# A change to a kernel

A Trainium2 kernel in raw Bass. Each change is traced through the code before it is run; then its result is given, and at the end why.

## The inputs

From the reference program:

~~~python
D_MODEL = 1024
BATCH = 1
SEQ = 512
DEPTH = 2
DEC_BATCH = 8
DEC_SEQ = 1
PAST_LEN = 2048
PAGE_SIZE = 128
D_SSM = D_MODEL // 2
SSM_GROUP = 16
N_GROUPS = D_SSM // SSM_GROUP
SSM_N = 64
N_HEADS = 8
HEAD_DIM = 64
D_ATT = N_HEADS * HEAD_DIM
IDX_HEADS = 8
IDX_DIM = 64
INDEX_TOPK = 256
Q_BLOCK = 32
IDX_SCALE = IDX_DIM ** -0.5 * IDX_HEADS ** -0.5
ATT_SCALE = HEAD_DIM ** -0.5
D_FF = 2816
EPS = 1e-6
IN_WIDTHS = (D_SSM, D_ATT, D_ATT, D_ATT, IDX_HEADS * IDX_DIM, IDX_DIM, IDX_HEADS, D_MODEL, D_MODEL)
IN_WIDTH = sum(IN_WIDTHS)
kernel_name = "hybrid_s5_dsa_macaron_decode_step"
_gather_rows = jax.vmap(lambda rows, ids: rows[ids])
~~~

The reference program's inputs, by name, type and shape:

~~~text
x_prompt: float32 [1, 512, 1024]
x_sample: float32 [8, 1, 1024]
cache_k: float32 [2, 160, 128, 8, 64]
cache_v: float32 [2, 160, 128, 8, 64]
cache_idx_k: float32 [2, 160, 128, 64]
state_ssm_re: float32 [2, 8, 32, 64]
state_ssm_im: float32 [2, 8, 32, 64]
page_table: int32 [8, 16]
c_prompt: float32 [1, 1024]
c_sample: float32 [8, 1024]
mod_w: float32 [2, 1024, 9216]
mod_b: float32 [2, 9216]
norm_pre: float32 [2, 3, 1024]
norm_post: float32 [2, 3, 1024]
ffn1_in: float32 [2, 1024, 5632]
ffn1_out: float32 [2, 2816, 1024]
w_in: float32 [2, 1024, 4680]
ssm_log_dt: float32 [2, 32]
ssm_a_re: float32 [2, 32, 64]
ssm_a_im: float32 [2, 32, 64]
ssm_b_re: float32 [2, 32, 64, 16]
ssm_b_im: float32 [2, 32, 64, 16]
ssm_c_re: float32 [2, 32, 16, 64]
ssm_c_im: float32 [2, 32, 16, 64]
ssm_d: float32 [2, 512]
glu_w: float32 [2, 512, 1024]
glu_v: float32 [2, 512, 1024]
w_branch_attn: float32 [2, 512, 1024]
w_out: float32 [2, 1024, 1024]
ffn2_in: float32 [2, 1024, 5632]
ffn2_out: float32 [2, 2816, 1024]
~~~

## The kernel

This version passes the check below. Parts that the changes do not touch are left out, as marked.

~~~python
import concourse.bass as bass
import concourse.mybir as mybir
import numpy as np
FP32 = mybir.dt.float32
FP32R = mybir.dt.float32r
BF16 = mybir.dt.bfloat16
I32 = mybir.dt.int32
ALU = mybir.AluOpType
ACT = mybir.ActivationFunctionType
AX = mybir.AxisListType
P = 128
EPS = 1e-6
# ... lines 13 to 17 left out
        self.eng, self.sem, self.n, self.off = eng, sem, 0, None
# ... lines 19 to 22 left out
    def wait(self, back=0):
        self.eng.wait_ge(self.sem, self.n - back if self.off is None else self.off + (self.n - back))
    def step(self, ins):
        self(ins)
        self.wait()
# ... lines 28 to 39 left out
class Chunk:
    def __init__(self, base, shift, elems, in_place=False):
        self.slot, self.shift, self.elems, self.base, self.in_place = base % 4, shift, elems, base, in_place
    def number(self, plus=0):
        return self.base + plus if self.shift is None else self.shift + (self.base + plus)
# ... lines 45 to 47 left out
def build(nc, io, dims):
    (L, T, DEC, DM, DFF, DSSM, GC, NG, NS, H, HD, IH, IDX, PAST, PAGE, NPHYS, TOPK_P, TOPK_S) = dims
    KD = DM // P
    TOK = T + DEC
    HALF = TOK // 2
    TT = T // P
# ... lines 54 to 56 left out
    NPG = PAST // PAGE
    GP = NG // 2
    DA = H * HD
    HPAD = TOK
    W_U, W_Q, W_V, W_QI = 0, DSSM, DSSM + 2 * DA, DSSM + 3 * DA
    W_KI = W_QI + IH * IDX
    KIW = IDX + IH
    W_GA = W_KI + KIW
    LC = 4
# ... lines 66 to 92 left out
    def chunk(name, j, i=0, stride=0):
        base = phases[name][0] + j
        if type(i) is int:
            base += i * stride
            return Chunk(base, None, sizes[base], in_place(base)) if base < CHUNKS else None
        return Chunk(base, i * stride, sizes[base], in_place(base))
    def sb(name, shape, dt=FP32):
        return nc.alloc_sbuf_tensor(name, shape, dt)
    x_at = (nc.sbuf_base + 31) // 32 * 32
    if x_at > nc.sbuf_base:
        nc.alloc_sbuf_tensor("align", [P, x_at - nc.sbuf_base], mybir.dt.uint8)
    xT = sb("xT", [P, KD, TOK])
    h_at = (nc.sbuf_base + 31) // 32 * 32
    h_hi = nc.alloc_sbuf_tensor("h_hi", [P, KD, HPAD], FP32R)
    l_at = (nc.sbuf_base + 31) // 32 * 32
    h_lo = nc.alloc_sbuf_tensor("h_lo", [P, KD, HPAD], FP32R)
# ... lines 109 to 113 left out
    ident = sb("ident", [P, P])
    ones = sb("ones", [P, P])
    sel18 = sb("sel18", [2 * NC, NC])
    samesample = sb("samesample", [P, P])
    before = sb("before", [P, P])
# ... lines 119 to 134 left out
    iota_f = sb("iota_f", [P, P])
# ... lines 136 to 157 left out
    v_s = mr("v_s", [KIW, DA])
# ... lines 159 to 162 left out
    kout_at = mr.at
# ... lines 164 to 171 left out
    def over(name, shape, at, dt=FP32):
        return nc.alloc_sbuf_tensor_at(name, shape, dt, offset=at)
# ... lines 174 to 196 left out
    NCH = T // LC
# ... lines 198 to 213 left out
    pw = raw("pw", [P, 9, 2, GP])
    ssm_at = mix.at
    mt = mix("mt", [P, 4, T])
    ecos = over("ecos", [P, 2, GP, NCH // 2], ssm_at)
    bx_at = mix.at
    BX = mix("BX", [P, 2, 4, LC, 2 * GC])
# ... lines 220 to 238 left out
    mix.at = kk_at + LC * 2 * GC * 4 * 2
# ... lines 240 to 249 left out
    S = mix("S", [P, PAGE + 1])
# ... lines 251 to 259 left out
    E = over("E", [P, 2, GP, NCH], x_at)
# ... lines 261 to 266 left out
    BXl = over("BXl", [P, 2, 4, 2 * GC], kiout_at)
# ... lines 268 to 278 left out
    vb = tail("vb", [P, 2, 2 * DEC])
    nsel8 = tail("nsel8", [P, DEC])
    assert tail.at <= ca_at
    tail.at = ca_at
    vP = tail("vP", [P, TT, DA])
    rv_at = tail.at
    rv = tail("rv", [P, PAGE, 4 * DEC], BF16)
    eq_at = tail.at
    eq = tail("eq", [P, PAGE + 1])
    gt = over("gt", [P, PAGE + 1], fin_at)
    sl = over("sl", [P, PAGE + 1], counting_at)
    kv0_at = rv_at + 2 * T * 4
# ... lines 291 to 294 left out
    bias_at = ar.at
    bias = ar("bias", [P, TT, T])
    score_at = ar.at
    score = ar("score", [P, 2, T])
    rl_at = ar.at
    rl = ar("rl", [P, 2, T])
    A = over("A", [P, 3, PAGE, 2], pT_at)
    OH = 8
    oh = [over(f"oh{i}", [P, PAGE // OH, P], l_at + i * (PAGE // OH * P * 2), BF16) for i in range(2)]
    index_beside = {14: (0, 1), 15: (2, 3, 4), 16: (5, 6, 7), 17: (8, 9, 10), 18: (11, 12), 19: (13, 14, 15),
                    20: (16, 17), 21: (18, 19), 22: (20, 21), 23: (22, 23)}
# ... lines 306 to 319 stand in the diff
    Ex = ay("Ex", [P, DEC, 2, H])
    b64 = ay("b64", [P, 6, DEC * H])
    of_head = ay("of_head", [DEC * H, H])
    of_sample = ay("of_sample", [DEC * H, DEC])
    dg64 = ay("dg64", [DEC * H, DEC * H])
    m64 = ay("m64", [DEC * H, 1])
    nl = ay("nl", [DEC, H])
    dgr = ay("dgr", [P, 2, P])
# ... lines 328 to 335 stand in the diff
    sems = {}
    def sem(name):
        if name not in sems:
            sems[name] = nc.alloc_semaphore(name)
        return sems[name]
    with nc.Block() as block:
        consts_ready, rows_in = sem("consts_ready"), sem("rows_in")
        pool_own, dve_own0 = sem("pool_own"), sem("dve_own0")
        x_turned, c_silued, c_turned = sem("x_turned"), sem("c_silued"), sem("c_turned")
        x_copied = sem("x_copied")
# ... lines 346 to 353 left out
        def _(pool):
# ... lines 355 to 373 left out
            wide = spread[:].rearrange("p (b g) -> p b g", g=NPG)
# ... lines 375 to 425 left out
    hi_done, lo_done, chunk_used = sem("hi_done"), sem("lo_done"), sem("chunk_used")
    ev_a, ev_d = sem("ev_a"), sem("ev_d")
    act_own, dve_own = sem("act_own"), sem("dve_own")
# ... lines 429 to 438 left out
    kout_sent = [sem(f"kout_sent{q}") for q in range(2)]
    (out_done, kout_ready, rows_out, turned, ssm_in, states_out, att_s_ready) = (
        sem(n) for n in ("out_done", "kout_ready", "rows_out", "turned", "ssm_in", "states_out",
                         "att_s_ready"))
    (dt_ready, angles_asked, mag_ready, sin_ready, raw_turned, h0_ready, cx_ready, bx_ready, c_turned2,
     b_turned, bt_ready, ct_ready, bu_ready, m_ready, w_ready, p_ready, c_done, yv_ready, y_hi_ready,
     snew_ready, ys_done, st_turned) = (sem(n) for n in (
# ... lines 446 to 448 left out
    (powers_ready, ca_ready, kk_done, t4_copied, t4_ready, s_ready, fin_ready, y_lo_ready, zeros_ready, pool_step) = (
        sem(n) for n in ("powers_ready", "ca_ready", "kk_done", "t4_copied", "t4_ready", "s_ready", "fin_ready",
                         "y_lo_ready", "zeros_ready", "pool_step"))
    SSM_IN = 16 * 9
    bl_ready = sem("bl_ready")
    q_held, qb_in = sem("q_held"), [sem(f"qb_in{q}") for q in range(2)]
    fill_done, glu_used = sem("fill_done"), sem("glu_used")
    sig_ready, part_ready = sem("sig_ready"), sem("part_ready")
    x_spilled, x_back, states_sent = sem("x_spilled"), sem("x_back"), sem("states_sent")
# ... lines 458 to 464 stand in the diff
     mixf_ready, mx_hi_ready, mx_lo_ready) = (sem(n) for n in (
         "page_rows_ready", "pages_in", "smp_ready", "first_scored", "kt_turned", "kt_ready", "sc_done", "sc_used",
         "cnt_ready", "tot_ready", "lanes_ready", "lanes_summed", "rv_ready", "oh_ready", "oh_used",
         "gi_ready", "kg_used", "vg_used", "nl_ready", "nl_spread", "mx_ready", "mx_turned", "mx_spread",
         "sm_ready", "es_done", "es_ready", "es_summed", "pall_ready", "att_s_hi", "mixf_ready", "mx_hi_ready",
         "mx_lo_ready"))
    dgr_ready = sem("dgr_ready")
    w_turned, nk_used = sem("w_turned"), sem("nk_used")
    mod_added, exd_zeroed, heads_masked, att_s_done = (sem(n) for n in ("mod_added", "exd_zeroed", "heads_masked", "att_s_done"))
    ranks_ready, distances_ready = sem("ranks_ready"), sem("distances_ready")
# ... lines 475 to 486 left out
    def layer(l):
        lds = bass.ds(l, 1)
# ... lines 489 to 497 stand in the diff
                def load(ch, parts):
                    if in_place(ch.base - 4 if ch.shift is None else ch.base):
                        sp.wait_ge(chunk_used, ch.number(-3))
                    elif ch.shift is not None or ch.base >= 4:
                        sp.wait_ge(lo_done, ch.number(-3))
# ... lines 503 to 566 left out
                def glu_pair(m):
                    glu_load(2 * m)
                    glu_load(2 * m + 1)
# ... lines 570 to 595 left out
                def query(b):
                    if b >= 2:
                        sp.wait_ge(kg_used, b - 1)
                    sp.dma_start(qb[:, b % 2, :], q_hold[b:b + 1, :].partition_broadcast(P)).then_inc(qb_in[b % 2], 16)
                glu_pair(2)
                sp.wait_ge(rl_used, (TT - 1) * IH)
                sp.wait_ge(q_held, 16)
                query(0)
                query(1)
                glu_pair(3)
                glu_pair(4)
# ... lines 607 to 618 stand in the diff
                    branch(m)
                sp.wait_ge(out_done, 16 * 5)
                sp.wait_ge(states_sent, 16 * 4)
                for q in kout_sent:
# ... lines 623 to 631 left out
            def _(act):
                own = Chain(act, act_own)
                def split(ch):
                    if ch is None:
                        return
                    act.wait_ge(stage_full[ch.slot], ch.arrivals())
                    if ch.shift is not None or ch.base >= 4:
                        act.wait_ge(chunk_used, ch.number(-3))
                    nc.scalar.activation(w_hi[:, ch.slot, 0:ch.elems], stage[:, ch.slot, 0:ch.elems], ACT.Copy)\
                        .then_inc(hi_done, 1)
# ... lines 642 to 646 left out
                def square(src, n, shift=0):
# ... lines 648 to 850 left out
                for u in range(8):
# ... lines 852 to 854 left out
                    act.wait_ge(chunk_used, chunk('qk', u).number(1))
# ... lines 856 to 858 left out
                def key_rows(t):
                    act.wait_ge(turned, t + 1)
                    if t >= 2:
                        act.wait_ge(kout_sent[t % 2], 16 * (t // 2))
                    nc.scalar.activation(kout[:, t % 2, :], PS[:, 0, t % 2, :], ACT.Copy).then_inc(kout_ready, 1)
# ... lines 864 to 866 left out
                split(chunk('v', 3))
# ... lines 868 to 885 stand in the diff
                NU = TT * H
                def exps(n):
# ... lines 888 to 891 left out
                    nc.scalar.activation(ex[:, n % 2, 0:nk], lg[:, n % 2, 0:nk], ACT.Exp, bias=att1[:, 1, n:n + 1],
                                         accum_out=att1[:, 2, n:n + 1]).then_inc(ex_ready, 1)
                def turned_out(n):
# ... lines 895 to 898 left out
                    nc.scalar.activation(pT[:, n % 2, 0:nk], PS[:, 1, n % 2, 0:nk], ACT.Copy).then_inc(pt_ready, 1)
                def attended(t):
                    act.wait_ge(pv_done, (t + 1) * H)
                    nc.scalar.activation(h_hi[:, 4:8, t * P:(t + 1) * P], PS[:, 2, 0, :].rearrange("p (f q) -> p f q", f=4),
                                         ACT.Copy).then_inc(att_hi, 1)
                def half_tanh(f):
                    if f % 4 == 1:
                        act.wait_ge(fill_done, (f + 3) // 2)
                    else:
                        act.wait_ge(chunk_used, chunk('glu', f // 2).number(1))
# ... lines 909 to 915 stand in the diff
                    if n % 4 == 1:
# ... lines 917 to 922 left out
                        attended(n // H - 1)
# ... lines 924 to 936 stand in the diff
                    act.wait_ge(mixf_ready, m + 1)
                    nc.scalar.activation(mx_hi[:, m:m + 1, :], sq[:, m % 2:m % 2 + 1, :], ACT.Copy).then_inc(mx_hi_ready, 1)
                def out_tiles(i):
                    for u in range(4):
                        split(chunk('wo', u + 2, i, 4))
                        n = 8 * 3 + u
                        act.wait_ge(chunk_used, chunk('wo', u, i, 4).number(1))
# ... lines 944 to 955 left out
            def _(pe):
                def mm(out, lhsT, rhs, start=True, stop=True):
                    return nc.tensor.matmul(out, lhsT, rhs, start=start, stop=stop)
# ... lines 959 to 1079 left out
                def turn(out, in_, size, p0=0):
                    return nc.tensor.transpose(out, in_, ident[p0:p0 + size, p0:p0 + size])
# ... lines 1082 to 1334 left out
                def fill(f):
# ... lines 1336 to 1344 left out
                    pe.wait_ge(lo_done, ch.number(1))
                    for k in range(KD // 2):
                        for w, x in ((w_hi, y_hi), (w_hi, y_lo), (lows(ch), y_hi)):
# ... lines 1348 to 1353 stand in the diff
                logits(1)
                for n in range(len(units_)):
                    if n + 2 < len(units_):
                        logits(n + 2)
                    if n == 0:
                        pe.wait_ge(ev_a, evicts_a['glu'])
                    turn_scaled(n)
                    if n:
# ... lines 1362 to 1368 stand in the diff
                values(len(units_) - 1)
# ... lines 1370 to 1395 stand in the diff
                    if v >= 4:
                        pe.wait_ge(ev_d, evicts_d['br'] + v - 3)
                    tile(v % 4, [(chunk('br', v), 0, KD // 2, P)], (h_hi, h_lo), first=KD // 2)
                evicted('wo')
                pe.wait_ge(mx_lo_ready, KD)
                with pe.Fori(0, 2) as i:
                    for u in range(4):
                        pe.wait_ge(ev_a, i * 4 + (evicts_a['wo'] + u - 3))
# ... lines 1404 to 1410 left out
            def _(dve):
                own = Chain(dve, dve_own)
                def split(ch):
                    if ch is None:
                        return
                    dve.wait_ge(hi_done, ch.number(1))
                    nc.vector.tensor_tensor(lows(ch)[:, ch.slot, 0:ch.elems], stage[:, ch.slot, 0:ch.elems],
                                            w_hi[:, ch.slot, 0:ch.elems].bitcast(FP32), ALU.subtract).then_inc(lo_done, 1)
# ... lines 1419 to 1560 left out
                def tt(o, a, b, op):
                    own.step(nc.vector.tensor_tensor(o, a, b, op))
# ... lines 1563 to 1567 left out
                eye8 = ident[0:DEC, 0:DEC].unsqueeze(2).to_broadcast([DEC, DEC, IH])
# ... lines 1569 to 1679 left out
                levels = 7
                def rotations(first, end):
                    for q in range(first, end):
                        n = 1 << q
                        cn, sn = (pw[:, 2 + q, r].unsqueeze(2).to_broadcast([P, GP, n]) for r in range(2))
                        c0, s0 = E[:, 0, :, 0:n], E[:, 1, :, 0:n]
                        x1, x2 = ecos[:, 0, :, 0:n], ecos[:, 1, :, 0:n]
                        own(nc.vector.tensor_tensor(x1, c0, cn, ALU.mult))
                        tt(x2, s0, sn, ALU.mult)
                        tt(E[:, 0, :, n:2 * n], x1, x2, ALU.subtract)
# ... lines 1690 to 1695 stand in the diff
                    tt(V(16), V(14), V(15), ALU.add)
                    own.step(nc.vector.reciprocal(V(17), V(16)))
                    stt(V(18), V(12), -1.0, V(0), ALU.add, ALU.mult)
                    tt(V(19), V(13), V(1), ALU.mult)
                    tt(V(18), V(18), V(19), ALU.add)
                    tt(V(20), V(18), V(17), ALU.mult)
                    tt(V(21), V(13), V(0), ALU.mult)
                    stt(V(22), V(12), -1.0, V(1), ALU.add, ALU.mult)
                    tt(V(21), V(21), V(22), ALU.subtract)
                    tt(V(23), V(21), V(17), ALU.mult)
                    zr, zi = (V(q).unsqueeze(2).to_broadcast([P, GP, GC]) for q in (20, 23))
                    for r, (x, y, op) in enumerate(((0, 1, ALU.subtract), (1, 0, ALU.add))):
                        own(nc.vector.tensor_tensor(bbt[:, 0], braw[:, x], zr, ALU.mult))
                        tt(bbt[:, 1], braw[:, y], zi, ALU.mult)
                        tt(bb[:, r], bbt[:, 0], bbt[:, 1], op)
                halves_of_states = ((slice(0, NS), slice(0, GC)), (slice(NS, P), slice(GC, 2 * GC)))
                def powered_inputs(t, r):
                    at = slice(4 * t, 4 * t + 4)
                    if t and r == 0:
                        dve.wait_ge(b_turned, 2 * t)
                    br, bi = (bb[:, q, at, :].unsqueeze(2).to_broadcast([P, 4, LC - 1, GC]) for q in range(2))
                    pr, pi = (apr[:, q, at, :].unsqueeze(3).to_broadcast([P, 4, LC - 1, GC]) for q in range(2))
                    (x, y, op), (z, w, _) = (((br, pr, ALU.subtract), (bi, pi, None)), ((br, pi, ALU.add), (bi, pr, None)))[r]
                    own(nc.vector.tensor_tensor(btmp[:, 0], x, y, ALU.mult))
                    own.step(nc.vector.tensor_tensor(btmp[:, 1], z, w, ALU.mult))
                    for rows, ch in halves_of_states:
                        own(nc.vector.tensor_tensor(BX[rows, r, :, 0:LC - 1, ch], btmp[rows, 0], btmp[rows, 1], op))
                        last = nc.vector.tensor_copy(BX[rows, r, :, LC - 1, ch], bb[rows, r, at, :])
                        if rows.start == 0 or r == 0:
                            own(last)
                    if r == 0:
                        own.wait()
                    else:
                        last.then_inc(bx_ready, 1)
                def plain_inputs(t):
                    if t:
                        dve.wait_ge(kk_done, t)
                    for rows, ch in halves_of_states:
                        own(nc.vector.tensor_copy(BXl[rows, :, :, ch], bb[rows, :, 4 * t:4 * t + 4, :]))
                    own.wait()
                    dve.sem_inc(bl_ready, 1)
# ... lines 1737 to 1776 left out
                for u in range(4):
# ... lines 1778 to 1780 left out
                    if u == 2:
                        poles()
                        dve.wait_ge(x_spilled, 16)
                        own(nc.vector.memset(E[:, 0, :, 0:1], 1.0))
                        own.step(nc.vector.memset(E[:, 1, :, 0:1], 0.0))
                        rotations(0, 2)
# ... lines 1787 to 1811 stand in the diff
                dve.sem_inc(zeros_ready, 1)
# ... lines 1813 to 1832 left out
                for g in range(16):
                    t = g // 4
# ... lines 1835 to 1845 stand in the diff
                        own(nc.vector.tensor_scalar(wT[:].rearrange("p t h -> p (t h)"), PS[:, 3, 1, 404:404 + TT * IH], IDX_SCALE, None, ALU.mult))
                    selection_step(g)
# ... lines 1848 to 1857 stand in the diff
                        plain_inputs(t + 1)
                def sample_states():
                    dve.wait_ge(bu_ready, 4)
                    ar_, ai_ = (V(q).unsqueeze(1).to_broadcast([P, DEC, GP]) for q in (12, 13))
                    h0r, h0i = (h0T[:, r].rearrange("p (b g) -> p b g", g=GP) for r in range(2))
                    x1, x2 = (stmp[:, r].rearrange("p (b g) -> p b g", g=GP) for r in range(2))
                    for r, (u, w, op) in enumerate(((h0r, h0i, ALU.subtract), (h0i, h0r, ALU.add))):
                        dst = snew[:, r].rearrange("p (b g) -> p b g", g=GP)
# ... lines 1866 to 1950 left out
                def slots_found():
# ... lines 1952 to 1959 left out
                    nc.vector.tensor_scalar(gi[:], f16, rk[:, 64:65], None, ALU.add).then_inc(gi_ready, 1)
                def new_logits():
                    dve.wait_ge(chunk_used, chunk('v', 3).number(1))
                    own.step(nc.vector.tensor_tensor(prn[:], q_s[:], k_s[:], ALU.mult))
# ... lines 1964 to 1972 stand in the diff
                    own.step(nc.vector.reduce_sum(Lg[:, b], prk[:].rearrange("p c (h d) -> p c h d", d=HD), AX.X))
                ATT_SCALE = HD ** -0.5
# ... lines 1975 to 1990 left out
                def attended(t):
                    dve.wait_ge(att_hi, t + 1)
                    nc.vector.tensor_tensor(h_lo[:, 4:8, t * P:(t + 1) * P], PS[:, 2, 0, :].rearrange("p (f q) -> p f q", f=4),
                                            h_hi[:, 4:8, t * P:(t + 1) * P].bitcast(FP32), ALU.subtract).then_inc(att_lo, 1)
# ... lines 1995 to 1998 left out
                def gated_by_gate(f):
                    if f % 4 == 0:
                        dve.wait_ge(fill_done, (f + 2) // 2)
                    else:
                        dve.wait_ge(chunk_used, chunk('glu', f // 2 - 1).number(1))
                    nc.vector.scalar_tensor_tensor(gate_half(f), glu_out(f), 0.5, gate_half(f), ALU.mult, ALU.mult).then_inc(glu_used, 1)
                def gated_by_sigmoid(f):
                    dve.wait_ge(sig_ready, (f + 1) // 2)
# ... lines 2007 to 2014 stand in the diff
                    if n % H == 0 and n:
# ... lines 2016 to 2030 left out
                    if n == first_hot + OH:
                        signs_summed()
                    if n == first_hot + OH + 1:
                        slots_found()
                    if n in sample_beside:
# ... lines 2036 to 2087 stand in the diff
                    dve.wait_ge(chunk_used, chunk('br', m).number(1))
                    nc.vector.tensor_tensor(hf[:, m % 2, :].rearrange("p (b n) -> p b n", b=2), PS[:, m % 4, :, 0:HALF],
# ... lines 2090 to 2095 left out
                    nc.vector.tensor_tensor(mx_lo[:, m:m + 1, :], sq[:, m % 2:m % 2 + 1], mx_hi[:, m:m + 1, :].bitcast(FP32),
                                            ALU.subtract).then_inc(mx_lo_ready, 1)
# ... lines 2098 to 2115 left out
            def _(pool):
# ... lines 2117 to 2134 left out
                def powered_outputs(t):
# ... lines 2136 to 2140 left out
                    for k in range(0, LC, 2):
                        cr, cn = (C0[:, r, at, :].unsqueeze(2).to_broadcast([P, 4, 2, 2 * GC]) for r in range(2))
# ... lines 2143 to 2178 left out
                def rank_distances(q):
# ... lines 2180 to 2188 stand in the diff
                                   fill=-BIG, base=0, channel_multiplier=1).then_inc(causal_done, 1)
# ... lines 2190 to 2194 left out
                pool.wait_ge(ranks_ready, 1)
# ... lines 2196 to 2201 stand in the diff
                        pool.indirect_dma_start(out=buf[:, c, :], out_offset=None,
                                                in_=io[name].rearrange("l n s h d -> (l n s) (h d)"),
# ... lines 2204 to 2219 stand in the diff
        nc.all_engine_barrier()
        for name, s in sems.items():
            if not name.startswith(("pages_in", "k_in", "v_in")):
# ... lines 2223 to 2258 left out
def program(nc, shapes):
    io = {n: nc.dram_tensor(f"in_{n}", s, dt, kind="ExternalInput").ap() for n, (s, dt) in shapes.items()}
    B, T, DM = shapes['x_prompt'][0]
    DEC = shapes['x_sample'][0][0]
    L, NPHYS, PAGE, H, HD = shapes['cache_k'][0]
    IDX = shapes['cache_idx_k'][0][3]
    NG, NS = shapes['state_ssm_re'][0][2:]
    GC = shapes['ssm_b_re'][0][3]
# ... lines 2267 to 2269 left out
    IH = 8
# ... lines 2271 to 2290 left out
~~~

## The check

Each version is built for the chip and then run in the instruction-level simulator with its race detector on. The run must end, and the outputs must be finite and agree with the reference within bounds. A version can fail by a data race, a semaphore race, a deadlock, NaN or inf, wrong values, a read of memory that it has not written, or a refusal by the build. The simulator fills memory that was never written with NaN and refuses most reads of bytes that still belong to an earlier tile.

## Change 1, to the kernel above

~~~diff
--- before.py
+++ after.py
@@ -306,14 +306,13 @@
     lg_at = h_at
     lg = over("lg", [P, 2, T], lg_at)
     ex = over("ex", [P, 2, T], lg_at + 2 * T * 4)
-    K_BUFS = 3
+    KV_BUFS = 4
     ROWS = 2 * DA * 4
-    kv = [over(f"kv{i}", [P, 2, DA], at) for i, at in enumerate((
-        kv0_at, l_at, l_at + ROWS, bias_at, bias_at + ROWS, lg_at, lg_at + ROWS, rv_at))]
+    kv = [over(f"kv{i}", [P, 2, DA], at) for i, at in enumerate((kv0_at, rv_at, l_at, l_at + ROWS))]
     prk = over("prk", [P, 2, DA], ki_at)
     qb = over("qb", [P, 2, DA], rl_at)
-    Exd = over("Exd", [P, (2 * DEC + 2) * DEC * H], score_at)
-    own_head = over("own_head", [DEC * H, DA], kout_at)
+    Exd = over("Exd", [P, (2 * DEC + 2) * DEC * H], kout_at)
+    own_head = over("own_head", [DEC * H, DA], rl_at)
     prn = over("prn", [DEC, DA], l_at + KD // 2 * TOK * 4)
     ay = Region(qi_at, ylo_at)
     Lg = ay("Lg", [P, DEC, 2, H])
@@ -328,8 +327,11 @@
     sg = ay("sg", [P, 2, HALF])
     nld = ay("nld", [DEC, DEC, H])
     pnd = ay("pnd", [DEC, DEC, H])
-    sample_beside = {16 + 2 * b: b for b in range(DEC)}
+    sample_beside = {15 + b: b for b in range(DEC)}
     first_hot = 4
+    weighed = 24
+    first_value = weighed + 2
+    values_beside = {first_value: (0,), first_value + 1: (1, 2), first_value + 2: (3, 4), first_value + 3: (5, 6), first_value + 4: (7,)}
     PS = nc.alloc_psum_tensor("PS", [P, 4, 2, 512])
     def glu_out(f):
         return PS[:, 3, f % 2, 0:HALF]
@@ -458,7 +460,7 @@
     (idx_done, rl_ready, rl_used, causal_done, bias0, lg_done, neg_ready, ex_ready, pt_turned, pt_ready,
      pv_done, att_hi, att_lo) = (sem(n) for n in (
          "idx_done", "rl_ready", "rl_used", "causal_done", "bias0", "lg_done", "neg_ready", "ex_ready", "pt_turned", "pt_ready", "pv_done", "att_hi", "att_lo"))
-    k_in, v_in = ([sem(f"{n}{q}") for q in range(N)] for n, N in (("k_in", K_BUFS), ("v_in", DEC)))
+    k_in = [sem(f"k_in{q}") for q in range(KV_BUFS)]
     (page_rows_ready, pages_in, smp_ready, first_scored, kt_turned, kt_ready, sc_done, sc_used, cnt_ready, tot_ready,
      lanes_ready, lanes_summed, rv_ready, oh_ready, oh_used, gi_ready, kg_used, vg_used,
      nl_ready, nl_spread, mx_ready, mx_turned, mx_spread, sm_ready, es_done, es_ready, es_summed, pall_ready, att_s_hi,
@@ -489,9 +491,8 @@
         def rows_of(name, k0, nk, col, width):
             return W[name][lds, k0 * P if type(k0) is int else 0:(k0 + nk) * P if type(k0) is int else nk * P,
                            bass.ds(col, width)].rearrange("a (k p) n -> p (a k) n", p=P)
-        def arrived(b, bufs):
-            per_layer = 32 * len(range(b % bufs, DEC, bufs))
-            return l * per_layer + 32 * (b // bufs + 1)
+        def arrived(i):
+            return l * (32 * 2 * DEC // KV_BUFS) + 32 * (i // KV_BUFS + 1)
         with nc.Block() as block:
             @block.sync
             def _(sp):
@@ -607,12 +608,12 @@
                 glu_pair(5)
                 query(2)
                 query(3)
+                query(4)
                 glu_pair(6)
-                query(4)
                 query(5)
-                glu_pair(7)
                 query(6)
                 query(7)
+                glu_pair(7)
                 def branch(m):
                     load(chunk('br', m), rows_of('w_branch_attn', 0, KD // 2, m * P, P))
                 for m in range(3):
@@ -868,18 +869,19 @@
                 key_rows(2)
                 split(chunk('v', 4))
                 key_rows(3)
+                split(chunk('v', 5))
                 act.wait_ge(ranks_ready, 1)
                 for v in range(2):
                     for b in range(DEC):
                         last = nc.scalar.activation(rv[:, :, v * 2 * DEC + 2 * b:v * 2 * DEC + 2 * b + 2], A[:, 1 + v], ACT.Copy,
                                                     scale=owner[:, b:b + 1])
                 last.then_inc(rv_ready, 1)
-                split(chunk('v', 5))
                 act.wait_ge(fin_ready, 4)
-                act.wait_ge(chunk_used, chunk('v', 3).number(1))
-                for t in range(TT):
-                    nc.scalar.activation(vP[:, t, :], PS[:, 1 + t // 2, t % 2, :], ACT.Copy).then_inc(ev_a, 1)
-                nc.scalar.activation(v_s[0:DEC, :], PS[64:KIW, 3, 0, :], ACT.Copy).then_inc(ev_a, 1)
+                def values_out():
+                    act.wait_ge(chunk_used, chunk('v', 3).number(1))
+                    for t in range(TT):
+                        nc.scalar.activation(vP[:, t, :], PS[:, 1 + t // 2, t % 2, :], ACT.Copy).then_inc(ev_a, 1)
+                    nc.scalar.activation(v_s[0:DEC, :], PS[64:KIW, 3, 0, :], ACT.Copy).then_inc(ev_a, 1)
                 def rank_signs(q):
                     act.wait_ge(distances_ready, q + 1)
                     nc.scalar.activation(oh[q % 2][:], oh[q % 2][:], ACT.Sign).then_inc(oh_ready, 1)
@@ -909,7 +911,12 @@
                     if f >= 5:
                         act.wait_ge(part_ready, (f - 3) // 2)
                     nc.scalar.activation(sg[:, f // 2 % 2, :], glu_out(f), ACT.Tanh, scale=0.5).then_inc(sig_ready, 1)
+                def sample_weights():
+                    act.wait_ge(sm_ready, 1)
+                    nc.scalar.activation(Ex[:], Ex[:], ACT.Exp, scale=HD ** -0.5)
+                    nc.scalar.activation(b64[:, 3, :], b64[:, 3, :], ACT.Exp, scale=HD ** -0.5).then_inc(es_done, 1)
                 exps(0)
+                values_out()
                 for n in range(NU):
                     if n + 1 < NU:
                         exps(n + 1)
@@ -924,13 +931,12 @@
                     turned_out(n)
                     if 0 <= n - (first_hot - 1) < OH:
                         rank_signs(n - (first_hot - 1))
+                    if n == weighed + 1:
+                        sample_weights()
                 half_tanh(NU - 1)
                 attended(TT - 1)
-                act.wait_ge(sm_ready, 1)
-                nc.scalar.activation(Ex[:], Ex[:], ACT.Exp, scale=HD ** -0.5)
-                nc.scalar.activation(b64[:, 3, :], b64[:, 3, :], ACT.Exp, scale=HD ** -0.5).then_inc(es_done, 1)
                 act.wait_ge(att_s_done, 1)
-                last = nc.scalar.activation(h_hi[:, 4:8, T:TOK], PS[:, 1, 0, 0:4 * DEC].rearrange("p (f b) -> p f b", b=DEC), ACT.Copy)
+                last = nc.scalar.activation(h_hi[:, 4:8, T:TOK], PS[:, 2, 1, 0:4 * DEC].rearrange("p (f b) -> p f b", b=DEC), ACT.Copy)
                 last.then_inc(att_s_hi, 1)
                 for m in range(KD):
                     split(chunk('br', m + 2))
@@ -1348,6 +1354,16 @@
                             last = mm(glu_out(f), w[:, ch.slot, k * P:(k + 1) * P], x[:, k, half * HALF:(half + 1) * HALF],
                                       start=(k == 0 and w is w_hi and x is y_hi), stop=(k == KD // 2 - 1 and w is not w_hi))
                     last.then_inc(chunk_used if half else fill_done, 1)
+                sample_out = PS[0:DEC * H, 2, 1, :]
+                def new_values():
+                    pe.wait_ge(pall_ready, 1)
+                    mm(sample_out, pnd[:].rearrange("p b h -> p (b h)"), v_s[0:DEC, :], start=True, stop=False)
+                def sample_values(b):
+                    pe.wait_ge(k_in[b % KV_BUFS], arrived(DEC + b))
+                    for c in range(2):
+                        last = mm(sample_out, Exd[:, (2 * b + c) * DEC * H:(2 * b + c + 1) * DEC * H], kv[b % KV_BUFS][:, c, :],
+                                  start=False, stop=(b == DEC - 1 and c == 1))
+                    last.then_inc(vg_used, 1)
                 pe.wait_ge(rows_out, 1)
                 logits(0)
                 pe.wait_ge(kout_ready, TT)
@@ -1362,7 +1378,25 @@
                         values(n - 1)
                     if 0 <= n - first_hot < OH:
                         signed_sums(n - first_hot)
+                    if n == weighed:
+                        pe.wait_ge(mx_ready, 1)
+                        turn(PS[0:DEC * H, 2, 1, 192:192 + P], b64[:, 0, :], P).then_inc(mx_turned, 1)
+                    if n in values_beside:
+                        if n == first_value:
+                            new_values()
+                        for b in values_beside[n]:
+                            sample_values(b)
                     fill(n)
+                    if n == weighed:
+                        pe.wait_ge(mx_ready, 2)
+                        mm(PS[:, 2, 1, 320:384], ones[0:DEC * H, :], dg64[:]).then_inc(mx_spread, 1)
+                    if n == weighed + 1:
+                        pe.wait_ge(es_ready, 1)
+                        mm(PS[:, 2, 1, 384:448], ones[:], b64[:, 4, :]).then_inc(es_summed, 1)
+                    if n == first_hot + OH + 2:
+                        pe.wait_ge(gi_ready, 1)
+                        pe.wait_ge(nl_ready, 1)
+                        mm(PS[:, 2, 1, 128:128 + DEC * H], ones[0:DEC, :], nld[:].rearrange("p b h -> p (b h)")).then_inc(nl_spread, 1)
                     if n == first_hot + OH:
                         pe.wait_ge(lanes_ready, 3)
                         mm(PS[:, 2, 1, 64:64 + 4 * DEC], steps[:], rk[:, 66:66 + 4 * DEC]).then_inc(lanes_summed, 1)
@@ -1370,26 +1404,9 @@
                 pe.wait_ge(att_lo, TT)
                 pe.wait_ge(sig_ready, 2 * KD)
                 pe.wait_ge(glu_used, 2 * KD)
-                pe.wait_ge(nl_ready, 1)
-                mm(PS[:, 1, 0, 0:DEC * H], ones[0:DEC, :], nld[:].rearrange("p b h -> p (b h)")).then_inc(nl_spread, 1)
-                pe.wait_ge(mx_ready, 1)
-                turn(PS[0:DEC * H, 1, 1, 0:P], b64[:, 0, :], P).then_inc(mx_turned, 1)
-                pe.wait_ge(mx_ready, 2)
-                mm(PS[:, 2, 0, 64:128], ones[0:DEC * H, :], dg64[:]).then_inc(mx_spread, 1)
-                pe.wait_ge(es_ready, 1)
-                mm(PS[:, 3, 0, 64:128], ones[:], b64[:, 4, :]).then_inc(es_summed, 1)
-                pe.wait_ge(pall_ready, 1)
-                out = PS[0:DEC * H, 0, 0, :]
-                mm(out, pnd[:].rearrange("p b h -> p (b h)"), v_s[0:DEC, :], start=True, stop=False)
-                for b in range(DEC):
-                    pe.wait_ge(v_in[b], arrived(b, DEC))
-                    for c in range(2):
-                        last = mm(out, Exd[:, (2 * b + c) * DEC * H:(2 * b + c + 1) * DEC * H], kv[b][:, c, :],
-                                  start=False, stop=(b == DEC - 1 and c == 1))
-                last.then_inc(vg_used, 1)
                 pe.wait_ge(heads_masked, 1)
                 for f in range(4):
-                    last = mm(PS[:, 1, 0, f * DEC:(f + 1) * DEC], own_head[:, f * P:(f + 1) * P], of_sample[:])
+                    last = mm(PS[:, 2, 1, f * DEC:(f + 1) * DEC], own_head[:, f * P:(f + 1) * P], of_sample[:])
                 last.then_inc(att_s_done, 1)
                 pe.wait_ge(att_s_ready, 1)
                 for v in range(KD):
@@ -1690,6 +1707,13 @@
                         own(nc.vector.tensor_tensor(x1, c0, sn, ALU.mult))
                         tt(x2, s0, cn, ALU.mult)
                         tt(E[:, 1, :, n:2 * n], x1, x2, ALU.add)
+                def last_rotation(r):
+                    n = NCH // 2
+                    cn, sn = (pw[:, 2 + levels - 1, q].unsqueeze(2).to_broadcast([P, GP, n]) for q in ((0, 1), (1, 0))[r])
+                    x1, x2 = ecos[:, 0], ecos[:, 1]
+                    own(nc.vector.tensor_tensor(x1, E[:, 0, :, 0:n], cn, ALU.mult))
+                    tt(x2, E[:, 1, :, 0:n], sn, ALU.mult)
+                    tt(E[:, r, :, n:2 * n], x1, x2, (ALU.subtract, ALU.add)[r])
                 def held_inputs():
                     tt(V(14), V(0), V(0), ALU.mult)
                     tt(V(15), V(1), V(1), ALU.mult)
@@ -1787,25 +1811,26 @@
                     if u == 3:
                         rotations(2, 5)
                 split(chunk('ki', 2))
-                rotations(5, 6)
                 for u in range(4):
                     split(chunk('u', u + 2))
                     if u == 0:
                         dve.wait_ge(ev_a, evicts_a['ki'] + 1)
                         samples_operands()
-                        rotations(6, 7)
-                        held_inputs()
-                    if u == 1:
+                        rotations(5, 6)
                         new_keys()
-                        dve.wait_ge(h0_ready, 1)
-                        own(nc.vector.memset(BXl[:], 0.0))
-                        own.step(nc.vector.memset(BX[:], 0.0))
-                        plain_inputs(0)
                     for g in scored_beside(u):
                         weighted(g)
-                    if u == 2:
-                        powered_inputs(0, 0)
-                        powered_inputs(0, 1)
+                        if g in (0, 2):
+                            last_rotation(g // 2)
+                        if g == 5:
+                            held_inputs()
+                        if g == 7:
+                            dve.wait_ge(h0_ready, 1)
+                            own(nc.vector.memset(BXl[:], 0.0))
+                            own.step(nc.vector.memset(BX[:], 0.0))
+                            plain_inputs(0)
+                        if g in (11, 13):
+                            powered_inputs(0, (g - 11) // 2)
                 own.wait()
                 own(nc.vector.memset(T4[:], 0.0))
                 own.step(nc.vector.memset(W4[:, :, :, 0:1], 0.0))
@@ -1835,11 +1860,11 @@
                     split(chunk('gates', g + 2))
                     if g % 4 == 0:
                         products(t)
-                        if t < 3:
-                            powered_inputs(t + 1, 0)
                     if g % 4 == 1:
                         scans(t)
                     if g % 4 == 2:
+                        if t < 3:
+                            powered_inputs(t + 1, 0)
                         skipped(t)
                     if g == 13:
                         dve.wait_ge(tot_ready, 14)
@@ -1848,10 +1873,10 @@
                     if g >= 14:
                         for n in index_beside[g]:
                             head_score(n)
-                    if g % 4 == 0 and t < 3:
-                        powered_inputs(t + 1, 1)
                     if g % 4 == 1:
                         turned_back(t)
+                    if g % 4 == 2 and t < 3:
+                        powered_inputs(t + 1, 1)
                     if g % 4 == 2 and t:
                         y_lower(t - 1)
                     if g % 4 == 3 and t < 3:
@@ -1964,9 +1989,9 @@
                     own.step(nc.vector.reduce_sum(nl[:], prn[:].rearrange("p (h d) -> p h d", d=HD), AX.X))
                     nc.vector.tensor_tensor(nld[:], nl[:].unsqueeze(1).to_broadcast([DEC, DEC, H]), eye8, ALU.mult).then_inc(nl_ready, 1)
                 def key_products(b):
-                    dve.wait_ge(k_in[b % K_BUFS], arrived(b, K_BUFS))
+                    dve.wait_ge(k_in[b % KV_BUFS], arrived(b))
                     dve.wait_ge(qb_in[b % 2], 16 * (b // 2 + 1))
-                    nc.vector.tensor_tensor(prk[:], kv[b % K_BUFS][:], qb[:, b % 2, :].unsqueeze(1).to_broadcast([P, 2, DA]), ALU.mult)\
+                    nc.vector.tensor_tensor(prk[:], kv[b % KV_BUFS][:], qb[:, b % 2, :].unsqueeze(1).to_broadcast([P, 2, DA]), ALU.mult)\
                         .then_inc(kg_used, 1)
                 def key_logits(b):
                     dve.wait_ge(kg_used, b + 1)
@@ -2007,8 +2032,52 @@
                     dve.wait_ge(glu_used, (f + 1) // 2)
                     nc.vector.scalar_tensor_tensor(gate_half(f), sg[:, f // 2 % 2, :], 1.0, gate_half(f), ALU.add, ALU.mult)\
                         .then_inc(part_ready, 1)
+                square = ident[0:DEC * H, 0:DEC * H]
+                def bh(i):
+                    return b64[:, i].rearrange("p (b h) -> p b h", h=H)
+                def sample_maxima():
+                    wide = Lg[:].rearrange("p b c h -> p (b c) h")
+                    tt(wide, wide, vb[:, 0].unsqueeze(2).to_broadcast([P, 2 * DEC, H]), ALU.add)
+                    dve.wait_ge(nl_spread, 1)
+                    own(nc.vector.tensor_tensor(bh(1), PS[:, 2, 1, 128:128 + DEC * H].rearrange("p (b h) -> p b h", h=H),
+                                                vb[:, 1, 0:DEC].unsqueeze(2).to_broadcast([P, DEC, H]), ALU.add))
+                    nc.vector.tensor_tensor(bh(0), Lg[:, :, 0], Lg[:, :, 1], ALU.max).then_inc(mx_ready, 1)
+                def maxima_spread():
+                    dve.wait_ge(mx_turned, 1)
+                    own.step(nc.vector.reduce_max(m64[:], PS[0:DEC * H, 2, 1, 192:192 + P], AX.X))
+                    nc.vector.tensor_scalar(dg64[:], square, m64[:, 0:1], None, ALU.mult).then_inc(mx_ready, 1)
+                def sample_lowered():
+                    dve.wait_ge(mx_spread, 1)
+                    tt(b64[:, 2], PS[:, 2, 1, 320:384], b64[:, 1], ALU.max)
+                    own(nc.vector.tensor_tensor(b64[:, 3], b64[:, 1], b64[:, 2], ALU.subtract))
+                    for c in range(2):
+                        i = nc.vector.tensor_tensor(Ex[:, :, c], Lg[:, :, c], bh(2), ALU.subtract)
+                        if c == 0:
+                            own(i)
+                    i.then_inc(sm_ready, 1)
+                def weights_added():
+                    dve.wait_ge(es_done, 1)
+                    nc.vector.tensor_tensor(bh(4), Ex[:, :, 0], Ex[:, :, 1], ALU.add).then_inc(es_ready, 1)
+                def weights_scaled():
+                    dve.wait_ge(es_summed, 1)
+                    tt(b64[:, 5], PS[:, 2, 1, 384:448], b64[:, 3], ALU.add)
+                    own.step(nc.vector.reciprocal(b64[:, 5], b64[:, 5]))
+                    dve.wait_ge(exd_zeroed, 1)
+                    for c in range(2):
+                        diagonal = Exd[:, c * DEC * H:c * DEC * H + DEC * (2 * DEC + 1) * H]\
+                            .rearrange("p (b x) -> p b x", b=DEC)[:, :, 0:H]
+                        own(nc.vector.tensor_tensor(diagonal, Ex[:, :, c], bh(5), ALU.mult))
+                    tt(b64[:, 3], b64[:, 3], b64[:, 5], ALU.mult)
+                    nc.vector.tensor_tensor(pnd[:], b64[0:DEC, 3, :].rearrange("p (b h) -> p b h", h=H), eye8, ALU.mult)\
+                        .then_inc(pall_ready, 1)
                 lowered(0)
                 for n in range(TT * H):
+                    if n == weighed:
+                        sample_maxima()
+                    if n == weighed + 1:
+                        sample_lowered()
+                    if n == weighed + 2:
+                        weights_scaled()
                     if n + 1 < TT * H:
                         lowered(n + 1)
                     scaled_diagonal(n)
@@ -2036,52 +2105,22 @@
                         key_products(sample_beside[n])
                     if n - 1 in sample_beside:
                         key_logits(sample_beside[n - 1])
+                    if n == weighed - 1:
+                        own(nc.vector.reduce_sum(of_head[:], square.rearrange("p (b h) -> p h b", h=H), AX.X))
+                        own(nc.vector.reduce_sum(of_sample[:], square.rearrange("p (b h) -> p b h", h=H), AX.X))
+                    if n == weighed:
+                        maxima_spread()
+                    if n == weighed + 1:
+                        weights_added()
                 split(chunk('glu', 2 * KD + 1))
                 gated_by_sigmoid(TT * H - 1)
                 attended(TT - 1)
-                dve.wait_ge(out_done, 16 * 5)
-                for q in kout_sent:
-                    dve.wait_ge(q, 16 * (TT // 2))
-                square = ident[0:DEC * H, 0:DEC * H]
-                own(nc.vector.reduce_sum(of_head[:], square.rearrange("p (b h) -> p h b", h=H), AX.X))
-                own(nc.vector.reduce_sum(of_sample[:], square.rearrange("p (b h) -> p b h", h=H), AX.X))
-                wide = Lg[:].rearrange("p b c h -> p (b c) h")
-                tt(wide, wide, vb[:, 0].unsqueeze(2).to_broadcast([P, 2 * DEC, H]), ALU.add)
-                dve.wait_ge(nl_spread, 1)
-                def bh(i):
-                    return b64[:, i].rearrange("p (b h) -> p b h", h=H)
-                own(nc.vector.tensor_tensor(bh(1), PS[:, 1, 0, 0:DEC * H].rearrange("p (b h) -> p b h", h=H),
-                                            vb[:, 1, 0:DEC].unsqueeze(2).to_broadcast([P, DEC, H]), ALU.add))
-                nc.vector.tensor_tensor(bh(0), Lg[:, :, 0], Lg[:, :, 1], ALU.max).then_inc(mx_ready, 1)
-                dve.wait_ge(mx_turned, 1)
-                own.step(nc.vector.reduce_max(m64[:], PS[0:DEC * H, 1, 1, 0:P], AX.X))
-                nc.vector.tensor_scalar(dg64[:], ident[0:DEC * H, 0:DEC * H], m64[:, 0:1], None, ALU.mult).then_inc(mx_ready, 1)
-                dve.wait_ge(mx_spread, 1)
-                tt(b64[:, 2], PS[:, 2, 0, 64:128], b64[:, 1], ALU.max)
-                own(nc.vector.tensor_tensor(b64[:, 3], b64[:, 1], b64[:, 2], ALU.subtract))
-                for c in range(2):
-                    i = nc.vector.tensor_tensor(Ex[:, :, c], Lg[:, :, c], bh(2), ALU.subtract)
-                    if c == 0:
-                        own(i)
-                i.then_inc(sm_ready, 1)
-                dve.wait_ge(es_done, 1)
-                nc.vector.tensor_tensor(bh(4), Ex[:, :, 0], Ex[:, :, 1], ALU.add).then_inc(es_ready, 1)
-                dve.wait_ge(es_summed, 1)
-                tt(b64[:, 5], PS[:, 3, 0, 64:128], b64[:, 3], ALU.add)
-                own.step(nc.vector.reciprocal(b64[:, 5], b64[:, 5]))
-                dve.wait_ge(exd_zeroed, 1)
-                for c in range(2):
-                    diagonal = Exd[:, c * DEC * H:c * DEC * H + DEC * (2 * DEC + 1) * H]\
-                        .rearrange("p (b x) -> p b x", b=DEC)[:, :, 0:H]
-                    own(nc.vector.tensor_tensor(diagonal, Ex[:, :, c], bh(5), ALU.mult))
-                tt(b64[:, 3], b64[:, 3], b64[:, 5], ALU.mult)
-                nc.vector.tensor_tensor(pnd[:], b64[0:DEC, 3, :].rearrange("p (b h) -> p b h", h=H), eye8, ALU.mult).then_inc(pall_ready, 1)
-                dve.wait_ge(vg_used, 1)
+                dve.wait_ge(vg_used, DEC)
                 nc.vector.tensor_tensor(own_head[:].rearrange("p (h d) -> p h d", d=HD),
-                                        PS[0:DEC * H, 0, 0, :].rearrange("p (h d) -> p h d", d=HD),
+                                        PS[0:DEC * H, 2, 1, :].rearrange("p (h d) -> p h d", d=HD),
                                         of_head[:].unsqueeze(2).to_broadcast([DEC * H, H, HD]), ALU.mult).then_inc(heads_masked, 1)
                 dve.wait_ge(att_s_hi, 1)
-                nc.vector.tensor_tensor(h_lo[:, 4:8, T:TOK], PS[:, 1, 0, 0:4 * DEC].rearrange("p (f b) -> p f b", b=DEC),
+                nc.vector.tensor_tensor(h_lo[:, 4:8, T:TOK], PS[:, 2, 1, 0:4 * DEC].rearrange("p (f b) -> p f b", b=DEC),
                                         h_hi[:, 4:8, T:TOK].bitcast(FP32), ALU.subtract).then_inc(att_s_ready, 1)
                 for m in range(KD):
                     split(chunk('br', m + 2))
@@ -2180,9 +2219,10 @@
                     n = PAGE // OH
                     if q >= 2:
                         pool.wait_ge(oh_used, q - 1)
-                    pool.tensor_tensor(oh[q % 2][:], iota_f[:].unsqueeze(1).to_broadcast([P, n, P]),
-                                       eq[:, q * n:(q + 1) * n].unsqueeze(2).to_broadcast([P, n, P]), ALU.subtract)\
-                        .then_inc(distances_ready, 1)
+                    for s in range(0, n, 4):
+                        last = pool.tensor_tensor(oh[q % 2][:, s:s + 4, :], iota_f[:].unsqueeze(1).to_broadcast([P, 4, P]),
+                                                  eq[:, q * n + s:q * n + s + 4].unsqueeze(2).to_broadcast([P, 4, P]), ALU.subtract)
+                    last.then_inc(distances_ready, 1)
                 pool.memset(bias[:, 0, 0:P], 0.0).then_inc(bias0, 1)
                 pool.wait_ge(bias0, 1)
                 pool.affine_select(out=bias[:, 0, 0:P], in_=bias[:, 0, 0:P], pattern=[[-1, P]], compare_op=ALU.is_ge,
@@ -2196,6 +2236,10 @@
                 pool.wait_ge(chunk_used, chunk('v', 3).number(1))
                 for q in range(OH):
                     rank_distances(q)
+                for q in kout_sent:
+                    pool.wait_ge(q, 16 * (TT // 2))
+                pool.wait_ge(out_done, 16 * 5)
+                pool.memset(Exd[:], 0.0).then_inc(exd_zeroed, 1)
                 pool.wait_ge(gi_ready, 1)
                 def gather(name, b, buf, arrived):
                     for c in range(2):
@@ -2204,16 +2248,15 @@
                                                 in_offset=bass.IndirectOffsetOnAxis(ap=gi[:, 2 * b + c:2 * b + c + 1], axis=0))\
                             .then_inc(arrived, 16)
                 for b in range(DEC):
-                    if b >= K_BUFS:
-                        pool.wait_ge(kg_used, b - K_BUFS + 1)
-                    gather('cache_k', b, kv[b % K_BUFS], k_in[b % K_BUFS])
-                pool.wait_ge(kg_used, DEC)
+                    if b >= KV_BUFS:
+                        pool.wait_ge(kg_used, b - KV_BUFS + 1)
+                    gather('cache_k', b, kv[b % KV_BUFS], k_in[b % KV_BUFS])
                 for b in range(DEC):
-                    if b == K_BUFS:
-                        pool.wait_ge(att_lo, TT)
-                        pool.wait_ge(mx_ready, 1)
-                        pool.memset(Exd[:], 0.0).then_inc(exd_zeroed, 1)
-                    gather('cache_v', b, kv[b], v_in[b])
+                    if b < KV_BUFS:
+                        pool.wait_ge(kg_used, DEC - KV_BUFS + b + 1)
+                    else:
+                        pool.wait_ge(vg_used, b - KV_BUFS + 1)
+                    gather('cache_v', b, kv[b % KV_BUFS], k_in[b % KV_BUFS])
                 sum_squares(4)
     with nc.Fori(0, L) as l:
         layer(l)
~~~

### Trace

1. Hunks in diff order.
- Buffers: `kv` goes from 8 to 4 slots at `kv0_at`, `rv_at`, `l_at`, `l_at+4096`. `Exd` moves to `kout_at` and `own_head` to `rl_at`.
- Tables: `sample_beside` is n=15..22, `weighed`=24, `values_beside` is n=26..30.
- Semaphores: `k_in` serves K and V, `v_in` goes, and `arrived` is rewritten.
- SP: queries 4..7 are reordered around `glu_pair(6)` and `(7)`.
- ACT: `split(v,5)` is earlier, `values_out` follows `exps(0)`, and `sample_weights` runs at n=25.
- PE: the small sample products and sample values move into the loop, all in bank `PS[:,2,1]`.
- DVE: `last_rotation`, `held_inputs`, `plain_inputs` and `powered_inputs` move; sample softmax runs at n=24..26.
- Pool: `rank_distances` is cut into 4-row pieces, the `Exd` memset is earlier, and the gathers have new waits.

2. Slots. T=512 and DA=512, so ROWS=4096. `rv` is 128·32·2=8192 bytes; `kv[1]` takes its first half and `kv[0]` its second, ending at `eq_at`. PE reads `rv` in `signed_sums` for n=4..11. Gathers wait for `gi_ready`, set by `slots_found` at n=13 from those sums. `kv[2]` and `kv[3]` take `l_at`..+8192, the two `oh` buffers, also finished by then. `h_lo[:,4:8]` starts at 4·520·4=8320, beyond them. Whatever lines 291-294 place near `rv_at` is left out; `rv` itself rules out another tenant through n=11.

3. Counts. Each slot gets 4 gathers of 32, or 128 per layer, which matches `32*2*8//4`. K b=0 waits 32, K b=4 waits 64, V b=0 (i=8) waits 96, and V b=4 (i=12) waits 128. Could two uses of one slot fill one wait? K b=4 is issued after `kg_used`≥1, and V b=0 after `kg_used`≥5, which is product 4, the slot's last K. V b=4 follows `vg_used`≥1. At most one slot use is in flight, so the Trainium skill's warning about DMAs sharing a semaphore is met. The prefix `k_in` is still excluded from the layer clear, as `l*128` requires.

4. Gather progress. V 0..3 need `kg_used` 5..8, reached at n=19..22. PE uses V 0 at n=26, 1 and 2 at 27, 3 and 4 at 28, 5 and 6 at 29, and 7 at 30. V 4 waits on value 0 and V 7 on value 3 at n=28. There is no cycle.

5. SP order. `query(b)` waits `kg_used`≥b-1. Query 2 needs 1 (n=15), query 4 needs 3 (n=17), query 7 needs 6 (n=20). Can `glu_pair(6)` block query 5, which DVE needs at n=20? Chunk 13 replaces chunk 9. From the `fill_done` and `chunk_used` waits, chunk 9 is finished by fill(19) at the latest. PE reaches fill(19) without DVE's n=20 work. `glu_pair(7)` would need chunk 11, finished at fill(23), while key 7 is due at n=22; query 7 now precedes it, so that closes. `glu_pair(5)` needs fill(15) and key 2 is due at n=17, also closed.

6. Early `Exd`. It is 18·64·4=4608 bytes. `kout` holds 2·512 floats, 4096 bytes, judging by the full-bank copy into it, so 512 bytes spill past. Pool waits both `kout_sent` and `out_done` 80 before the memset. The owner of the spill is left out. Could `out_done` be issued by SP after query 2, which now depends on this Pool code? The printed SP run from `glu_pair(2)` through the branch loop has only loads and queries, followed at once by its own `out_done` wait. Any SP output therefore comes earlier.

7. Bank (2,1), in time order. Lanes are written at n=12 and read in `slots_found`. At n=14 PE waits `gi_ready` and `nl_ready` before writing 128:192. Is `nl_ready` set by then? The call is left out, but `prn` lies at `l_at+8320`, which `attended(0)` writes at n=8, so a sane call is earlier. DVE reads 128:192 at n=24 before incrementing `mx_ready`, and PE's turn waits for 1. The second product waits `mx_ready` 2, after the `reduce_max` own step. The third waits `es_ready`, behind the 320:384 read. `new_values` waits `pall_ready`, behind the 384:448 read. No two engines meet in the bank.

8. Accumulation. `new_values` starts the group on partitions 0..63. Between n=26 and n=30 the new code issues no other start in bank (2,1); attention output uses (2,0), glu (3,x). The Trainium skill's PSUM page clears bits per bank and quadrant, so neighbouring banks leave the sum alone. b=7,c=1 stops, and DVE waits `vg_used` 8. The later four head products wait `heads_masked`, and both readers finish before `att_s_ready` lets branch tiles in.

9. Loop cycles. At n=24 PE turns after DVE's opening `sample_maxima`, then runs fill(24), then waits `mx_ready` 2. At n=24 DVE has no gate work and needs nothing of fill(24) before `maxima_spread`, so it proceeds. At n=25 DVE opens on `mx_spread`. ACT's closing `sample_weights` may need fill(25), which PE issues before waiting `es_ready`. `weights_added` follows. At n=26 `weights_scaled` opens DVE's trip, with `es_summed` from the end of PE's 25 and `exd_zeroed` from long before. `pall_ready` releases PE before fill(26). Closed.

10. ACT moves. `exps(0)` needs DVE's maximum, hence PE's logits(0). PE needs `ev_a` for glu only at n=0 before `turn_scaled(0)`, and `values_out` follows `exps(0)` directly. It reads banks 1 and 2, which PE does not write before that wait.

11. Overlays. `own_head` covers `qb[:,0]`; all products are done before `vg_used` 8. Ex, b64 and dg64 sit between `Lg` and `dgr`, both already used inside the loop.

12. Rotation. NCH=128, n=64, and index 2+7-1=8 fits `pw`'s 9. r=0 gives c·cn-s·sn; r=1 swaps to c·sn+s·cn. r=0 writes only the upper half of E[0], so r=1 reads intact inputs. `held_inputs` at g=5 precedes `plain_inputs` at g=7 and powers at 11 and 13. This needs `scored_beside` to cover those g, which is left out. The PE order that consumes `bx_ready` is also left out, so the move to g%4==2 cannot be fully checked.

13. Pool pieces. 4 pieces of 4 cover 16 rows. Only the last increments; per the Trainium skill each Q7 core finishes its share of one instruction before the next, so the last completion covers all. None reads another's output.

14. Forecast: no fault follows from the printed lines. The riskiest new access is the shared bank (2,1) with PE products mid-loop, closed by `pe.wait_ge(pall_ready, 1)` and the `mx_ready` and `es_ready` waits. Remaining risk is the unseen tenant past `kout` and the moved SSM steps. A pass is expected.

Verdict before the run: it passes the check (chance of passing: 75 in 100).

### Result

The version failed with a data race.

~~~text
RaceCondition: Single-core race (core 0)
READ(prk_166) without proper synchronization with prior op WRITE(prk_166) which is DVE instruction #1145, but this READ is only synchronized with DVE instructions through #1144.
Prior Instruction I-12823 : DVE TensorTensor wait:S[qb_in1]>=16 out=[dt.float32@prk_166_set:[[1024, 128], [1, 1024]]] in=[dt.float32@kv1_163_set:[[1024, 128], [1, 1024]], dt.float32@qb_167_set+512:[[1024, 128], [0, 2], [1, 512]]] op=AluOpType.mult  update:S[kg_used]++1
Current Instruction I-12825 : DVE TensorReduce wait:S[kg_used]>=1 out=[dt.float32@Lg_171_set:[[128, 128], [1, 16]]] in=[dt.float32@prk_166_set:[[1024, 128], [64, 16], [1, 64]]] op=AluOpType.add axis=AxisListType.X  update:S[dve_own]++1
~~~

## Trying a fix

The writer I-12823 reads `kv1` and waits `qb_in1` at 16, so it is `key_products(1)`. The reader I-12825 waits `kg_used` at 1, so it is `key_logits(0)`. Both use the single buffer `prk`. The loop prints the products before the logits. With the old `16 + 2 * b` the two never met in one trip; the change to `sample_beside = {15 + b: b for b in range(DEC)}` makes n=16 run product 1 before logits 0. Product 1 overwrites product 0, and `kg_used` at 1 covers only product 0. Waiting for 2 would silence the race and reduce the wrong sample. A repair has to read `prk` before it is refilled: putting `key_logits` first does that, since its `own.step` waits for the reduction, and keeps one sample per trip. The same order serves n=16 to 22. The trace checked `qb` and `kv` reuse, not `prk`.

~~~diff
--- before.py
+++ after.py
@@ -2102,8 +2102,8 @@
                     if n == first_hot + OH + 1:
                         slots_found()
+                    if n - 1 in sample_beside:
+                        key_logits(sample_beside[n - 1])
                     if n in sample_beside:
                         key_products(sample_beside[n])
-                    if n - 1 in sample_beside:
-                        key_logits(sample_beside[n - 1])
                     if n == weighed - 1:
                         own(nc.vector.reduce_sum(of_head[:], square.rearrange("p (b h) -> p h b", h=H), AX.X))
~~~

Each `key_logits(b)` now waits for product b, reduces it and finishes before `key_products(b + 1)` writes `prk`. The last reduction is at n=23, before `sample_maxima` at n=24. No count changes, and each product stays in its trip, so the query and gather waits still close. The remaining risk is a second fault that the first hid in the later softmax and value steps, in bank (2,1), or in the unseen tenant past `kout`. The printed waits there appear complete, so a pass is likely. Chance of passing: 82 in 100.

The patched version passed the check.

The run confirms that the swap removes the race and that no second fault shows in the simulator; the patched version was not run on a chip. The patch cures the fault: each product is now reduced before the next one replaces it. It gives up the chance to issue `key_products(b + 1)` ahead of `key_logits(b)`, and keeps `{15 + b: b for b in range(DEC)}`. A second `prk` slot would be another way to mend it, if the layout left out here has room.

## Why change 1 failed

The rule comes from the message and the code: a buffer without slots must be read before its next write, and the read must wait for the write that it uses. Before the change, products fell on even trips and logits on odd ones, which kept that order.

A chip would be harmed by the overwrite alone. The VectorE page adds that its DRAIN does not make a same-engine read-after-write safe.

The trace in hindsight. Step 1 listed "`sample_beside` is n=15..22", but no step ran the DVE trip that holds `key_products` and `key_logits`. Steps 3 to 5 used `kg_used` only to free gather slots and queries. They never asked whether each product was consumed before the next one. Step 10 lists too little: `values_out` also reads `PS[64:KIW, 3, 0, :]`, and the printed `fill` calls come after PE's `ev_a` wait.

The printed code was enough: `prk = over("prk", [P, 2, DA], ki_at)` has no slot index, and the context lines put products before `n - 1 in sample_beside`. Running trips n=15 and n=16 by hand shows the order.

Step 14 said that no fault follows from the printed lines, ranked bank (2,1) as the riskiest place and forecast a pass. The first and the last of these are false for the version that was run; with the swap, the patched version passed with the bank (2,1) code unchanged. The slot and semaphore counts of steps 2 and 3 hold.

To carry over. When a schedule table changes which trips do the work, run consecutive trips in code order for each single-buffered intermediate. Check that its reader comes before the next writer and waits for the right increment.
